# A change to a kernel

A Trainium2 kernel in Tile for eight cores. Each change is traced through the code before it is run; then its result is given, and at the end why.

## The inputs

From the reference program:

~~~python
D_MODEL = 1024
BATCH = 1
SEQ = 512
DEPTH = 2
F32 = jnp.float32
N_MIXERS = 4
N_META = 16
EXPAND = 2
D_INNER = EXPAND * D_MODEL
RMS_EPS = 1e-6
LN_EPS = 1e-5
ROPE_THETA = 10000.0
Q_BLOCK = 128
HY_SHORT = 3
HY_EMB = 33
HY_BANDS = (HY_EMB - 1) // 2
HY_HIDDEN = 64
HY_SHORT_DECAY_PCT = 0.3
HY_LONG_DECAY_PCT = 1.5
HY_DECAY_TARGET = 1e-2
HY_FILTER_EPS = 1e-6
DA_HEAD_DIM = 64
DA_V_DIM = 2 * DA_HEAD_DIM
DA_HEADS = D_INNER // DA_V_DIM
DA_QK = DA_HEADS * 2 * DA_HEAD_DIM
DA_NORM_EPS = 1e-5
GDN_HEAD_DIM = 128
GDN_V_HEADS = D_INNER // GDN_HEAD_DIM
GDN_K_HEADS = GDN_V_HEADS // 2
GDN_QK = GDN_K_HEADS * GDN_HEAD_DIM
GDN_SHORT = 3
GDN_CHUNK = 64
CF_WIDTH = 31
N_A = (DEPTH + 3) // N_MIXERS
N_B = (DEPTH + 2) // N_MIXERS
N_C = (DEPTH + 1) // N_MIXERS
N_D = DEPTH // N_MIXERS
kernel_name = "hybrid_bidir_interleaved_encoder"
~~~

## The kernel

This version passes the check below. Parts that the changes do not touch are left out, as marked.

~~~python
import contextlib
import math
import numpy as np
import ml_dtypes
from concourse import mybir
import concourse.bass as bass
AF = mybir.ActivationFunctionType
OP = mybir.AluOpType
AX = mybir.AxisListType
BF = mybir.dt.bfloat16
F32 = mybir.dt.float32
GROUPS = [list(range(8))]
T = 528
NM = 16
NX = 512
NFFT = 2 * T
NF = T + 1
D = 1024
CH = 256
LAM_INIT = 0.8 - 0.6 * math.exp(-0.3)
# ... lines 21 to 26 left out
def _tables():
    bf = ml_dtypes.bfloat16
    idx = np.arange(NF, dtype=np.int64)
    ang = 2.0 * np.pi * ((idx[:, None] * idx[None, :]) % NFFT) / NFFT
    cs = np.stack([np.cos(ang), np.sin(ang)], axis=1)
    main = np.ascontiguousarray(cs[:512].reshape(4, 128, 2, NF).transpose(1, 0, 2, 3)).astype(bf)
    tail = np.ascontiguousarray(cs[512:]).astype(bf)
    tl = np.linspace(0.0, 1.0, T, dtype=np.float32)[:, None].astype(np.float64)
    w = 2.0 * math.pi * np.arange(T)[:, None] / T
    bands = np.linspace(1e-4, 15.0, 16, dtype=np.float32)[None, :].astype(np.float64)
    z = np.concatenate([tl, np.cos(bands * w), -np.sin(bands * w)], axis=1).T
    z2 = np.concatenate([
        np.concatenate([z[:, 0:256], z[:, 512:528]], axis=1),
        np.concatenate([z[:, 256:512], z[:, 512:528]], axis=1)], axis=0).astype(np.float32)
    mx = math.log(1e-2) / 0.3
    mn = math.log(1e-2) / 1.5
    deltas = np.abs(np.linspace(mn, mx, 2048, dtype=np.float32)).astype(np.float32)[None, :]
    pc = np.zeros((128, 10), np.float32)
    wf = np.full(640, 2.0 / NFFT)
    wf[0] = 1.0 / NFFT
    wf[528] = 1.0 / NFFT
    tpad = np.zeros(640)
    tpad[:T] = tl[:, 0]
    for k in range(5):
        pc[:, k] = -tpad[k * 128:(k + 1) * 128]
        pc[:, 5 + k] = wf[k * 128:(k + 1) * 128]
    order = np.concatenate([np.concatenate([16 + r * 64 + np.arange(64), 2 * r + np.arange(2)]) for r in range(8)])
    inv = 10000.0 ** (-np.arange(0, 64, 2, dtype=np.float64) / 64)
    a = order[None, :] * inv[:, None]
# ... lines 56 to 88 stand in the diff
    with tc.sbuf_pool(name="cst", bufs=1) as cst, tc.psum_pool(name="mm", bufs=3) as pmm, \
            tc.psum_pool(name="sm", bufs=2) as psm:
        def mm_tile(shape, dt=F32):
            return pmm.tile(shape, dt, name="mmt", tag="mmt")
        def sm_tile(shape, dt=F32):
            return psm.tile(shape, dt, name="smt", tag="smt")
        hp = stack.enter_context(tc.sbuf_pool(name="hy", bufs=1))
# ... lines 96 to 104 stand in the diff
        prow = cst.tile([128, 128], BF, name="prow")
        delb = hp.tile([128, CH], F32, name="delb")
# ... lines 107 to 148 stand in the diff
        ssl = bass.ds(spid * CH, CH)
        wsrc = ins["hy_w_in"][0].rearrange("(k p) (s c) -> s p k c", p=128, s=4)
        def load_win(s):
            for hk in range(2):
                SP.dma_start(out=win[:, s, 4 * hk:4 * hk + 4, :], in_=wsrc[s, :, 4 * hk:4 * hk + 4, ssl])
        load_win(2)
        load_win(1)
        for k in range(4):
            SP.dma_start(out=tab[:, k, :, :], in_=d_main[:, k, :, :])
        SP.dma_start(out=tabt[:], in_=d_tail[:])
# ... lines 159 to 161 left out
        SP.dma_start(out=hown[0:64, :], in_=x[0, bass.ds(spid * 64, 64), :])
        SP.dma_start(out=hown[64:66, :], in_=ins["meta"][bass.ds(spid * 2, 2), :])
        wout = cst.tile([128, 2, D], BF, name="wout")
        SP.dma_start(out=wout[:], in_=ins["hy_w_out"][0].rearrange("(k p) n -> p k n", p=128))
        dwin = cst.tile([128, 4, 8, CH], BF, name="dwin")
        dsrc = ins["da_w_in"][0].rearrange("(k p) (s c) -> s p k c", p=128, s=4)
        for s in range(4):
            for hk in range(2):
                SP.dma_start(out=dwin[:, s, 4 * hk:4 * hk + 4, :], in_=dsrc[s, :, 4 * hk:4 * hk + 4, ssl])
        rope = cst.tile([128, 2080], BF, name="rope")
        SP.dma_start(out=rope[:], in_=d_rope[:])
        dwout = cst.tile([128, 2, D], BF, name="dwout")
# ... lines 174 to 187 stand in the diff
        V.tensor_copy(out=par[:], in_=prp[:])
        def col(r):
# ... lines 190 to 195 stand in the diff
        V.tensor_copy(out=w23f[:], in_=w23b[:])
        fsc = hp.tile([128, 4], F32, name="fsc")
        V.tensor_scalar_mul(fsc[:, 3:4], col(R_FR), 1.0 / (2.0 * math.pi))
        for i in range(3):
            V.tensor_tensor(fsc[:, i:i + 1], fsc[:, 3:4], col(R_B1 + i), OP.mult)
        hd_prev = None
        hdn3 = hp.tile([128, 272], BF, name="hdn3")
# ... lines 203 to 209 stand in the diff
            k_ = hp.tile([128, 272], F32, name=f"fk{i}")
            V.tensor_scalar(a_[:], ps[:], fsc[:, 3:4], fsc[:, i:i + 1], OP.mult, OP.add)
            V.tensor_scalar(k_[:], a_[:], MAGIC, MAGIC, OP.add, OP.subtract)
# ... lines 213 to 247 stand in the diff
        hcol = [(0, 0), (0, 128), (1, 0), (1, 128), (0, 256)]
        for k in range(5):
            n = 128 if k < 4 else NM
            h, c0 = hcol[k]
            ps = sm_tile([128, 2, CH])
            PE.matmul(ps[:n].rearrange("p a b -> p (a b)"), lhsT=hdn3[64 * h:64 * h + 64, c0:c0 + n],
                      rhs=w4[64 * h:64 * h + 64].rearrange("p a b -> p (a b)"), start=True, stop=True)
# ... lines 255 to 275 left out
        def proj(w, s, h, dst):
            for hf in range(2):
                for k in range(8):
                    PE.matmul(dst[:, hf, 0:264], lhsT=w[:, s, k, h * 128:(h + 1) * 128],
                              rhs=yT[:, k, hf * 264:(hf + 1) * 264], start=(k == 0), stop=(k == 7))
        ub = {}
        st = {}
        def stream(s, h, eng):
            ps = mm_tile([128, 2, 512])
            proj(win, s, h, ps)
            u = hp.tile([128, 530], BF, name=f"u{s}{h}")
            P.memset(u[:, 0:1], 0.0)
            P.memset(u[:, 529:530], 0.0)
            A.activation(u[:, 1:529].rearrange("p (a b) -> p a b", a=2), ps[:, :, 0:264], AF.Identity,
                         bias=col(R_BIN + 2 * s + h))
            c = hp.tile([128, T], BF, name=f"c{s}{h}")
            w = [col(R_CW + 6 * j + 2 * s + h) for j in range(3)]
            V.tensor_scalar(c[:], u[:, 1:529], w[1], col(R_CB + 2 * s + h), OP.mult, OP.add)
            V.scalar_tensor_tensor(c[:], u[:, 0:528], w[0], c[:], OP.mult, OP.add)
            V.scalar_tensor_tensor(c[:], u[:, 2:530], w[2], c[:], OP.mult, OP.add)
            st[s, h] = c
        vx = [None, None]
        vxs = [None, None]
        vxT = hp.tile([128, 5, CH], BF, name="vxT")
        vps = None
        for h in range(2):
            stream(2, h, V)
# ... lines 303 to 327 left out
        for f in range(5):
# ... lines 329 to 339 left out
            V.tensor_tensor(pa[:m], vs[:m], Hs[:m, f, 0, :].unsqueeze(1).broadcast_to([m, 2, CH]), OP.mult)
            V.tensor_tensor(pb[:m], vs[:m], Hs[:m, f, 1, :].unsqueeze(1).broadcast_to([m, 2, CH]), OP.mult)
            V.tensor_tensor(Y[:m, f, 0], pa[:m, 0], pb[:m, 1], OP.subtract)
            V.tensor_tensor(Y[:m, f, 1], pa[:m, 1], pb[:m, 0], OP.add)
        gate = [None, None]
        for h in range(2):
            stream(0, h, V)
# ... lines 347 to 353 stand in the diff
        yg = cst.tile([128, 2, 8, 66], BF, name="yg")
        for h in range(2):
            ps = mm_tile([128, 2, 512])
            for hf in range(2):
                i = 0
                for f in range(5):
# ... lines 360 to 364 left out
            cv = hp.tile([128, T], BF, name=f"cv{h}")
            V.scalar_tensor_tensor(cv[:].rearrange("p (a b) -> p a b", a=2), ps[:, :, 0:264], rn[:, h:h + 1],
                                   vxs[h][:].rearrange("p (a b) -> p a b", a=2), OP.mult, OP.add)
            V.tensor_tensor(yg[:, h, :, 0:64], cv[:, NM:T].rearrange("p (r t) -> p r t", r=8),
                            gate[h][:, NM:T].rearrange("p (r t) -> p r t", r=8), OP.mult)
            V.tensor_tensor(yg[:, h, :, 64:66], cv[:, 0:NM].rearrange("p (r t) -> p r t", r=8),
# ... lines 371 to 376 stand in the diff
            PE.transpose(pshT[:, k, :], hown[:, k * 128:(k + 1) * 128], ident[:66, :66])
        V.tensor_copy(out=hT[:], in_=pshT[:])
        g1 = dp.tile([128, 8, 66], BF, name="g1")
# ... lines 380 to 386 stand in the diff
                j = 4 * q + jj
                ps = mm_tile([128, 2, 512])
                for hf in range(2):
                    for h in range(2):
                        PE.matmul(ps[:, hf, 0:264], lhsT=wout[:, h, j * 128:(j + 1) * 128],
# ... lines 392 to 501 stand in the diff
            A.activation(raw[:].rearrange("p (a b) -> p a b", a=2), ps[:, :, 0:264], AF.Copy)
            pv = sm_tile([128, 5, 128], BF)
            for k in range(5):
                n = 128 if k < 4 else NM
                PE.transpose(pv[:n, k, :], raw[:, k * 128:k * 128 + n], ident)
# ... lines 507 to 598 stand in the diff
~~~

## The check

Each version is built for the chip and then run in the instruction-level simulator with its race detector on. The run must end, and the outputs must be finite and agree with the reference within bounds. A version can fail by a data race, a semaphore race, a deadlock, NaN or inf, wrong values, a read of memory that it has not written, or a refusal by the build. The simulator fills memory that was never written with NaN and refuses most reads of bytes that still belong to an earlier tile. Tile gives a tile its slot at its first write; tiles of one tag take their slots in the order in which the code first writes them, while other ready work may be reordered; a deadlock over slots is found when the kernel is built.

## Change 1, to the kernel above

~~~diff
--- before.py
+++ after.py
@@ -56,33 +56,52 @@
     c, s = np.cos(a), np.sin(a)
     cosk = np.concatenate([c, c, c, c], axis=0)
     sink = np.concatenate([-s, s, -s, s], axis=0)
-    xcols = np.concatenate([r * 66 + np.arange(64) for r in range(8)])
+    xcols = np.concatenate([r * 66 + b * 16 + np.arange(16) for b in range(4) for r in range(8)])
     cosq, sinq = cosk[:, xcols] * 0.125, sink[:, xcols] * 0.125
     rope = np.concatenate([cosk, sink, cosq, sinq], axis=1).astype(bf)
     ident = np.eye(128)
     perm = np.zeros((128, 128))
     for p in range(128):
         perm[p ^ 32, p] = 1.0
-    fold = np.zeros((128, 128))
+    pi = np.arange(128)
+    fold = (pi[:, None] % 32 == pi[None, :] % 32).astype(np.float32)
+    sel = np.zeros((128, 2, 32))
     for p in range(128):
-        fold[p, p % 64] = 1.0
-        fold[p, p % 64 + 64] = 1.0
-    mats = np.concatenate([ident, perm, np.ones((128, 128))], axis=1).astype(bf)
-    return main, tail, z2, deltas, pc, rope, mats, fold.astype(np.float32)
+        for b in range(2):
+            sel[p, b, b * 16 + p % 16] = 1.0
+    mats = np.concatenate([ident, perm, np.ones((128, 128)), sel.reshape(128, 64)], axis=1).astype(bf)
+    cf = np.zeros((128, 10 + 128 + 272), np.float32)
+    cf[:, 0:10] = pc
+    cf[:, 10:138] = fold
+    cf[:66, 138:] = z2
+    return main, tail, deltas, cf, rope, mats
 def kernel(tc, ins, outs):
     nc = tc.nc
     V, A, P, PE, SP = nc.vector, nc.scalar, nc.gpsimd, nc.tensor, nc.sync
     out = outs[0]
     ins = {k: v[tuple(slice(None) for _ in v.shape)] for k, v in ins.items()}
-    main_np, tail_np, z2_np, del_np, pc_np, rope_np, mats_np, fold_np = _tables()
+    main_np, tail_np, del_np, cf_np, rope_np, mats_np = _tables()
     d_main = nc.inline_tensor(main_np, name="c_dft")
     d_tail = nc.inline_tensor(tail_np, name="c_dftt")
-    d_z2 = nc.inline_tensor(z2_np, name="c_z2")
     d_del = nc.inline_tensor(del_np, name="c_del")
-    d_pc = nc.inline_tensor(pc_np, name="c_pc")
+    d_cf = nc.inline_tensor(cf_np, name="c_cf")
     d_rope = nc.inline_tensor(rope_np, name="c_rope")
     d_mats = nc.inline_tensor(mats_np, name="c_mats")
-    d_fold = nc.inline_tensor(fold_np, name="c_fold")
+    phase = {"pre": None, "acts": []}
+    def nosync(frm, to, why):
+        tc.add_manual_dep(frm, to.name, mybir.DependencyInfo(mybir.DependencyClass.NoSync, mybir.DependencyReason.SCHED_ONLY), reason=why)
+    def table(name):
+        pre = A.preload_act_table_set(name).ins
+        if phase["pre"] is not None:
+            nosync(pre, phase["pre"], "table order")
+        for i in phase["acts"]:
+            nosync(pre, i, "table order")
+        phase["pre"], phase["acts"] = pre, []
+    def tact(*args, **kw):
+        i = A.activation(*args, **kw).ins
+        nosync(i, phase["pre"], "table order")
+        phase["acts"].append(i)
+        return i
     spid = SP.partition_id()
     apid = A.partition_id()
     stack = contextlib.ExitStack()
@@ -96,9 +115,8 @@
         x = ins["x"]
         xt = hp.tile([128, 4, D], BF, name="xt")
         xm = hp.tile([NM, D], BF, name="xm")
-        mats = cst.tile([128, 384], BF, name="mats")
-        pc = cst.tile([128, 10], F32, name="pc")
-        z2 = hp.tile([66, 272], F32, name="z2")
+        mats = cst.tile([128, 448], BF, name="mats")
+        cf = cst.tile([128, 410], F32, name="cf")
         w1b = hp.tile([66, 128], BF, name="w1b")
         w23b = hp.tile([128, 2, 128], BF, name="w23b")
         w4 = hp.tile([128, 2, CH], BF, name="w4")
@@ -107,42 +125,39 @@
         V.memset(w1b[:], 0.0)
         V.memset(w23b[:], 0.0)
         V.memset(prow[:], 0.0)
+        R_B1, R_FR, R_NPRE, R_NPOST, R_SUB = 0, 3, 4, 20, 36
+        R_BIN, R_CW, R_CB, R_SK = 40, 48, 66, 72
         SP.dma_start(out=xm[:], in_=ins["meta"])
         for a in range(4):
             SP.dma_start(out=xt[:, a, :], in_=x[0, a * 128:(a + 1) * 128, :])
-        A.dma_start(out=z2[:], in_=d_z2[:])
-        for h in range(2):
-            A.dma_start(out=w1b[33 * h:33 * h + 33, 64 * h:64 * h + 64], in_=ins["hy_f_w1"][0])
-        R_B1, R_B2, R_B3, R_FR, R_NPRE, R_NPOST, R_SUB = 0, 1, 2, 3, 4, 20, 36
-        R_BIN, R_CW, R_CB, R_SK = 40, 48, 66, 72
-        for r, nme in ((R_B1, "hy_f_b1"), (R_B2, "hy_f_b2"), (R_B3, "hy_f_b3"), (R_FR, "hy_f_freq")):
-            for h in range(2):
-                A.dma_start(out=prow[r:r + 1, 64 * h:64 * h + 64], in_=ins[nme])
-        A.dma_start(out=pc[:], in_=d_pc[:])
-        A.dma_start(out=prow[R_NPRE:R_NPRE + 16, :], in_=ins["norm_pre"].rearrange("l (k p) -> (l k) p", p=128))
+        bsl = bass.ds(apid * CH, CH)
         A.dma_start(out=mats[:], in_=d_mats[:])
-        for h in range(2):
-            A.dma_start(out=w23b[64 * h:64 * h + 64, 0, 64 * h:64 * h + 64], in_=ins["hy_f_w2"][0])
-            A.dma_start(out=w23b[64 * h:64 * h + 64, 1, 64 * h:64 * h + 64], in_=ins["hy_f_w3"][0])
-        A.dma_start(out=prow[R_NPOST:R_NPOST + 16, :], in_=ins["norm_post"].rearrange("l (k p) -> (l k) p", p=128))
-        A.dma_start(out=prow[R_SUB:R_SUB + 1, :], in_=ins["da_subln"])
-        bsl = bass.ds(apid * CH, CH)
-        for s in range(4):
-            A.dma_start(out=prow[R_BIN + 2 * s:R_BIN + 2 * s + 2, :],
-                        in_=ins["hy_b_in"].rearrange("o (s c) -> (o s) c", s=4)[s, bsl].rearrange("(h p) -> h p", p=128))
+        A.dma_start(out=prow[R_BIN:R_BIN + 8, :].rearrange("(s h) p -> s h p", s=4),
+                    in_=ins["hy_b_in"].rearrange("o (s c) -> (o s) c", s=4)[:, bsl].rearrange("s (h p) -> s h p", p=128))
         for j in range(3):
-            for s in range(3):
-                r = R_CW + 6 * j + 2 * s
-                A.dma_start(out=prow[r:r + 2, :],
-                            in_=ins["hy_conv_w"].rearrange("o j (s c) -> (o j) s c", s=3)[j, s, bsl].rearrange("(h p) -> h p", p=128))
-        for s in range(3):
-            A.dma_start(out=prow[R_CB + 2 * s:R_CB + 2 * s + 2, :],
-                        in_=ins["hy_conv_b"].rearrange("o (s c) -> (o s) c", s=3)[s, bsl].rearrange("(h p) -> h p", p=128))
+            A.dma_start(out=prow[R_CW + 6 * j:R_CW + 6 * j + 6, :].rearrange("(s h) p -> s h p", s=3),
+                        in_=ins["hy_conv_w"][0, j].rearrange("(s c) -> s c", s=3)[:, bsl].rearrange("s (h p) -> s h p", p=128))
+        A.dma_start(out=prow[R_CB:R_CB + 6, :].rearrange("(s h) p -> s h p", s=3),
+                    in_=ins["hy_conv_b"].rearrange("o (s c) -> (o s) c", s=3)[:, bsl].rearrange("s (h p) -> s h p", p=128))
         A.dma_start(out=prow[R_SK:R_SK + 2, :], in_=ins["hy_skip"][0, bsl].rearrange("(h p) -> h p", p=128))
         A.dma_start(out=delb[:], in_=d_del[0:1, bsl].broadcast_to([128, CH]))
         for h in range(2):
             A.dma_start(out=w4[64 * h:64 * h + 64, :, :],
                         in_=ins["hy_f_w4"][0].rearrange("k (d c) -> k d c", d=2)[:, :, bsl])
+        for r, nme in ((0, "hy_f_b1"), (1, "hy_f_b2"), (2, "hy_f_b3"), (3, "hy_f_freq")):
+            P.dma_start(out=prow[r:r + 1, :].rearrange("r (h k) -> r h k", h=2), in_=ins[nme].unsqueeze(1).broadcast_to([1, 2, 64]))
+        P.dma_start(out=prow[R_NPRE:R_NPRE + 16, :], in_=ins["norm_pre"].rearrange("l (k p) -> (l k) p", p=128))
+        P.dma_start(out=prow[R_NPOST:R_NPOST + 16, :], in_=ins["norm_post"].rearrange("l (k p) -> (l k) p", p=128))
+        P.dma_start(out=prow[R_SUB:R_SUB + 1, :], in_=ins["da_subln"])
+        P.dma_start(out=cf[:], in_=d_cf[:])
+        for h in range(2):
+            P.dma_start(out=w1b[33 * h:33 * h + 33, 64 * h:64 * h + 64], in_=ins["hy_f_w1"][0])
+        for h in range(2):
+            P.dma_start(out=w23b[64 * h:64 * h + 64, 0, 64 * h:64 * h + 64], in_=ins["hy_f_w2"][0])
+            P.dma_start(out=w23b[64 * h:64 * h + 64, 1, 64 * h:64 * h + 64], in_=ins["hy_f_w3"][0])
+        pc = cf[:, 0:10]
+        fold = cf[:, 10:138]
+        z2 = cf[0:66, 138:410]
         win = hp.tile([128, 4, 8, CH], BF, name="win")
         tab = hp.tile([128, 4, 2, NF], BF, name="tab")
         tabt = hp.tile([17, 2, NF], BF, name="tabt")
@@ -174,14 +189,14 @@
         SP.dma_start(out=dwout[:], in_=ins["da_w_out"][0].rearrange("(k p) n -> p k n", p=128))
         lamb = cst.tile([128, 4, 64], BF, name="lamb")
         SP.dma_start(out=lamb[:], in_=ins["da_lambda"].rearrange("o a b -> o (a b)").broadcast_to([128, 256]).rearrange("p (a b) -> p a b", a=4))
-        gpf = cst.tile([128, 512], BF, name="gpf")
-        for h in range(2):
-            SP.dma_start(out=gpf[64 * h:64 * h + 64, :], in_=ins["norm_post"][1:2, 512 * h:512 * h + 512].broadcast_to([64, 512]))
-        fold = cst.tile([128, 128], F32, name="fold")
-        SP.dma_start(out=fold[:], in_=d_fold[:])
+        gpf = cst.tile([128, 256], BF, name="gpf")
+        for g in range(4):
+            SP.dma_start(out=gpf[32 * g:32 * g + 32, :], in_=ins["norm_post"][1:2, 256 * g:256 * g + 256].broadcast_to([32, 256]))
         ident = mats[:, 0:128]
         perm = mats[:, 128:256]
         ones = mats[:, 256:384]
+        sel = mats[:, 384:448].rearrange("p (b t) -> p b t", b=2)
+        table("natural_log_exp_and_others")
         prp = sm_tile([128, 128], BF)
         PE.transpose(prp[:], prow[:], ident)
         par = cst.tile([128, 128], F32, name="par")
@@ -190,6 +205,39 @@
             return par[:, r:r + 1]
         eps6 = cst.tile([128, 1], F32, name="eps6")
         V.memset(eps6[:], 1e-6)
+        gfull = hp.tile([128, 8, 128], BF, name="gfull")
+        P.tensor_copy(out=gfull[:], in_=par[:, R_NPRE:R_NPRE + 8].unsqueeze(2).broadcast_to([128, 8, 128]))
+        yT = hp.tile([128, 8, T], BF, name="yT")
+        sst = hp.tile([128, 5], F32, name="sst")
+        rst = hp.tile([128, 5], F32, name="rst")
+        V.memset(sst[:], 1.0)
+        junk = hp.tile([128, D], BF, name="junk")
+        junk2 = hp.tile([128, D], BF, name="junk2")
+        xn = hp.tile([128, 5, D], BF, name="xn")
+        for grp in ((0, 1, 2), (3, 4)):
+            for a in grp:
+                n = NM if a == 0 else 128
+                src = xm[:] if a == 0 else xt[:, a - 1, :]
+                if a % 2 == 0:
+                    A.activation(junk[:n], src, AF.Square, accum_out=sst[:n, a:a + 1])
+                else:
+                    V.scalar_tensor_tensor(junk2[:n], src, 1.0, src, OP.mult, OP.mult, accum_out=sst[:n, a:a + 1])
+            gs = slice(grp[0], grp[-1] + 1)
+            tact(rst[:, gs], sst[:, gs], AF.Ln, bias=eps6[:], scale=1.0 / D)
+            tact(rst[:, gs], rst[:, gs], AF.Exp, scale=-0.5)
+            for a in grp:
+                n = NM if a == 0 else 128
+                src = xm[:] if a == 0 else xt[:, a - 1, :]
+                V.tensor_scalar(xn[:n, a, :], src, rst[:n, a:a + 1], None, OP.mult)
+                ps = sm_tile([128, 8, 128], BF)
+                for k in range(8):
+                    PE.transpose(ps[:, k, 0:n], xn[:n, a, k * 128:(k + 1) * 128], ident[:n, :n])
+                c0 = 0 if a == 0 else NM + (a - 1) * 128
+                V.tensor_tensor(yT[:, :, c0:c0 + n], ps[:, :, 0:n], gfull[:, :, 0:n], OP.mult)
+        decay = hp.tile([128, 5, CH], F32, name="decay")
+        for k in range(5):
+            tact(decay[:, k, :], delb[:], AF.Exp, scale=pc[:, k:k + 1])
+        table("silu_and_others")
         w1f = hp.tile([66, 128], F32, name="w1f")
         w23f = hp.tile([128, 2, 128], F32, name="w23f")
         V.tensor_copy(out=w1f[:], in_=w1b[:])
@@ -203,7 +251,7 @@
         for i in range(3):
             ps = sm_tile([128, 272])
             if i == 0:
-                PE.matmul(ps[:], lhsT=w1f[:], rhs=z2[:], start=True, stop=True)
+                PE.matmul(ps[:], lhsT=w1f[:], rhs=z2, start=True, stop=True)
             else:
                 PE.matmul(ps[:], lhsT=w23f[:, i - 1, :], rhs=hd_prev[:], start=True, stop=True)
             a_ = hp.tile([128, 272], F32, name=f"fa{i}")
@@ -213,35 +261,9 @@
             V.tensor_tensor(a_[:], a_[:], k_[:], OP.subtract)
             if i < 2:
                 hd_prev = hp.tile([128, 272], F32, name=f"fh{i}")
-                A.activation(hd_prev[:], a_[:], AF.Sin, scale=2.0 * math.pi * (1.0 - 2.0 ** -21))
+                tact(hd_prev[:], a_[:], AF.Sin, scale=2.0 * math.pi * (1.0 - 2.0 ** -21))
             else:
-                A.activation(hdn3[:], a_[:], AF.Sin, scale=2.0 * math.pi * (1.0 - 2.0 ** -21))
-        gfull = hp.tile([128, 8, 128], BF, name="gfull")
-        P.tensor_copy(out=gfull[:], in_=par[:, R_NPRE:R_NPRE + 8].unsqueeze(2).broadcast_to([128, 8, 128]))
-        yT = hp.tile([128, 8, T], BF, name="yT")
-        sst = hp.tile([128, 5], F32, name="sst")
-        rst = hp.tile([128, 5], F32, name="rst")
-        junk = hp.tile([128, D], BF, name="junk")
-        junk2 = hp.tile([128, D], BF, name="junk2")
-        xn = hp.tile([128, 5, D], BF, name="xn")
-        for a in (4, 0, 1, 2, 3):
-            n = NM if a == 4 else 128
-            src = xm[:] if a == 4 else xt[:, a, :]
-            if a in (0, 2, 4):
-                A.activation(junk[:n], src, AF.Square, accum_out=sst[:n, a:a + 1])
-            else:
-                V.scalar_tensor_tensor(junk2[:n], src, 1.0, src, OP.mult, OP.mult, accum_out=sst[:n, a:a + 1])
-            A.activation(rst[:n, a:a + 1], sst[:n, a:a + 1], AF.Ln, bias=eps6[:n], scale=1.0 / D)
-            A.activation(rst[:n, a:a + 1], rst[:n, a:a + 1], AF.Exp, scale=-0.5)
-            V.tensor_scalar(xn[:n, a, :], src, rst[:n, a:a + 1], None, OP.mult)
-            ps = sm_tile([128, 8, 128], BF)
-            for k in range(8):
-                PE.transpose(ps[:, k, 0:n], xn[:n, a, k * 128:(k + 1) * 128], ident[:n, :n])
-            c0 = 0 if a == 4 else NM + a * 128
-            V.tensor_tensor(yT[:, :, c0:c0 + n], ps[:, :, 0:n], gfull[:, :, 0:n], OP.mult)
-        decay = hp.tile([128, 5, CH], F32, name="decay")
-        for k in range(5):
-            A.activation(decay[:, k, :], delb[:], AF.Exp, scale=pc[:, k:k + 1])
+                tact(hdn3[:], a_[:], AF.Sin, scale=2.0 * math.pi * (1.0 - 2.0 ** -21))
         filt = hp.tile([128, 5, 2, CH], BF, name="filt")
         fab = hp.tile([128, 5, 2, CH], BF, name="fab")
         hsd = hp.tile([128, 5, 2, CH], BF, name="hsd")
@@ -347,7 +369,7 @@
             ps = mm_tile([128, 2, 512])
             proj(win, 3, h, ps)
             sz = hp.tile([128, T], BF, name=f"sz{h}")
-            A.activation(sz[:].rearrange("p (a b) -> p a b", a=2), ps[:, :, 0:264], AF.Silu, bias=col(R_BIN + 6 + h))
+            tact(sz[:].rearrange("p (a b) -> p a b", a=2), ps[:, :, 0:264], AF.Silu, bias=col(R_BIN + 6 + h))
             g_ = hp.tile([128, T], BF, name=f"g{h}")
             V.tensor_tensor(g_[:], sz[:], st[0, h][:], OP.mult)
             gate[h] = g_
@@ -371,6 +393,7 @@
                             gate[h][:, 0:NM].rearrange("p (r t) -> p r t", r=8), OP.mult)
         stack.close()
         dp = stack.enter_context(tc.sbuf_pool(name="da", bufs=1, reuse_waits="tile"))
+        table("natural_log_exp_and_others")
         hT = dp.tile([128, 8, 66], BF, name="hT")
         pshT = sm_tile([128, 8, 66], BF)
         for k in range(8):
@@ -380,7 +403,31 @@
         P.tensor_copy(out=g1[:], in_=par[:, R_NPOST:R_NPOST + 8].unsqueeze(2).broadcast_to([128, 8, 66]))
         g2 = dp.tile([128, 8, 66], BF, name="g2")
         P.tensor_copy(out=g2[:], in_=par[:, R_NPRE + 8:R_NPRE + 16].unsqueeze(2).broadcast_to([128, 8, 66]))
-        ym = dp.tile([128, 8, 66], F32, name="ym")
+        hsq = dp.tile([128, 8, 66], BF, name="hsq")
+        A.activation(hsq[:], hT[:], AF.Square)
+        hg2 = dp.tile([128, 8, 66], BF, name="hg2")
+        V.tensor_tensor(hg2[:], hT[:], g2[:], OP.mult)
+        psv = sm_tile([128, 66])
+        for k in range(8):
+            PE.matmul(psv[:], lhsT=ones, rhs=hsq[:, k, :], start=(k == 0), stop=(k == 7))
+        shh = dp.tile([128, 66], F32, name="shh")
+        V.tensor_scalar(shh[:], psv[:], 1.0 / D, 1e-6, OP.mult, OP.add)
+        lt = dp.tile([128, 2, 64], F32, name="lt")
+        V.tensor_tensor(lt[:], lamb[:].rearrange("p (a b) d -> p a b d", b=2)[:, :, 0, :],
+                        lamb[:].rearrange("p (a b) d -> p a b d", b=2)[:, :, 1, :], OP.mult)
+        l2 = dp.tile([128, 2], F32, name="l2")
+        V.tensor_reduce(l2[:], lt[:], AX.X, OP.add)
+        tact(l2[:], l2[:], AF.Exp)
+        nlam = dp.tile([128, 1], F32, name="nlam")
+        V.tensor_tensor(nlam[:], l2[:, 1:2], l2[:, 0:1], OP.subtract)
+        V.tensor_scalar_add(nlam[:], nlam[:], -LAM_INIT)
+        slv = dp.tile([128, 1], F32, name="slv")
+        V.tensor_scalar_mul(slv[:], col(R_SUB), 1.0 - LAM_INIT)
+        av = dp.tile([128, 8, 66], BF, name="av")
+        ag2 = dp.tile([128, 8, 66], BF, name="ag2")
+        ysq = dp.tile([128, 8, 66], BF, name="ysq")
+        prd = dp.tile([128, 2, 8, 66], BF, name="prd")
+        rins = []
         for q in range(2):
             pout = dp.tile([128, 8, 4, 66], BF, name=f"po{q}")
             for jj in range(4):
@@ -392,110 +439,121 @@
                                   rhs=yg[:, h, 4 * hf:4 * hf + 4, :], start=(h == 0), stop=(h == 1))
                 src = ps[:, :, 0:264].rearrange("p a (r t) -> p a r t", r=4)
                 dst = pout[:, :, jj, :].rearrange("p (a r) t -> p a r t", a=2)
-                for hf in range(2):
-                    if hf == 0:
-                        A.activation(dst[:, hf], src[:, hf], AF.Copy)
-                    else:
-                        V.tensor_copy(out=dst[:, hf], in_=src[:, hf])
+                A.activation(dst[:, 0], src[:, 0], AF.Copy)
+                V.tensor_copy(out=dst[:, 1], in_=src[:, 1])
             rin = dp.tile([128, 8, 264], BF, name=f"ri{q}")
             with tc.collective(replica_groups=GROUPS, shared_outs=[rin[:]], sems=1) as cc:
                 (recv,) = cc.sems
                 inc = cc.remote_dma_broadcast_einops(rin[:], pout[:].rearrange("p s j t -> p s (j t)"), remote_sem=recv,
                                                      rearrange="R p S f -> S p R f")
                 cc.wait_inc(recv, inc, acquire=[rin[:]])
-            r4 = dp.tile([128, 4, 264], BF, name=f"r4{q}")
-            r2 = dp.tile([128, 2, 264], BF, name=f"r2{q}")
-            V.tensor_tensor(r4[:], rin[:, 0:4], rin[:, 4:8], OP.add)
-            V.tensor_tensor(r2[:], r4[:, 0:2], r4[:, 2:4], OP.add)
-            V.tensor_tensor(ym[:, 4 * q:4 * q + 4, :].rearrange("p j t -> p (j t)"), r2[:, 0], r2[:, 1], OP.add)
-        def token_rs(src, nm):
-            sq = dp.tile([128, 8, 66], BF, name="sq" + nm)
-            A.activation(sq[:], src, AF.Square)
-            ps = sm_tile([128, 66])
+            rins.append(rin)
+        pst = sm_tile([128, 3, 66])
+        for q in range(2):
+            jq = slice(4 * q, 4 * q + 4)
+            ps = mm_tile([128, 2, 512])
+            yv = ps[:, 0, 0:264].rearrange("p (j t) -> p j t", j=4)
+            for r in range(8):
+                PE.matmul(ps[:, 0, 0:264], lhsT=ident, rhs=rins[q][:, r, :], start=(r == 0), stop=(r == 7))
+            V.tensor_tensor(av[:, jq], yv, g1[:, jq], OP.mult)
+            A.activation(ysq[:, jq], yv, AF.Square)
+            V.tensor_tensor(prd[:, 0, jq], av[:, jq], hT[:, jq], OP.mult)
+            A.activation(prd[:, 1, jq], av[:, jq], AF.Square)
+            V.tensor_tensor(ag2[:, jq], av[:, jq], g2[:, jq], OP.mult)
+            for j in range(4 * q, 4 * q + 4):
+                PE.matmul(pst[:, 0, :], lhsT=ones, rhs=ysq[:, j, :], start=(j == 0), stop=(j == 7))
+            for i in range(2):
+                for j in range(4 * q, 4 * q + 4):
+                    PE.matmul(pst[:, 1 + i, :], lhsT=ones, rhs=prd[:, i, j, :], start=(j == 0), stop=(j == 7))
+        rs1 = dp.tile([128, 66], F32, name="rs1")
+        rs2 = dp.tile([128, 66], F32, name="rs2")
+        rc = dp.tile([128, 66], F32, name="rc")
+        t1 = dp.tile([128, 66], F32, name="mt1")
+        tact(rs1[:], pst[:, 0, :], AF.Ln, bias=eps6[:], scale=1.0 / D)
+        tact(rs1[:], rs1[:], AF.Exp, scale=-0.5)
+        V.tensor_tensor(t1[:], rs1[:], pst[:, 2, :], OP.mult)
+        V.scalar_tensor_tensor(t1[:], pst[:, 1, :], 2.0, t1[:], OP.mult, OP.add)
+        V.tensor_tensor(t1[:], t1[:], rs1[:], OP.mult)
+        V.scalar_tensor_tensor(t1[:], t1[:], 1.0 / D, shh[:], OP.mult, OP.add)
+        tact(rs2[:], t1[:], AF.Ln)
+        tact(rs2[:], rs2[:], AF.Exp, scale=-0.5)
+        V.tensor_tensor(rc[:], rs1[:], rs2[:], OP.mult)
+        y2 = dp.tile([128, 8, 66], BF, name="y2")
+        y2b = dp.tile([128, 8, 66], BF, name="y2b")
+        evs = []
+        for q in range(2):
+            jq = slice(4 * q, 4 * q + 4)
+            V.tensor_tensor(y2b[:, jq], hg2[:, jq], rs2[:].unsqueeze(1).broadcast_to([128, 4, 66]), OP.mult)
+            V.tensor_tensor(y2[:, jq], ag2[:, jq], rc[:].unsqueeze(1).broadcast_to([128, 4, 66]), OP.mult)
+            V.tensor_tensor(y2[:, jq], y2[:, jq], y2b[:, jq], OP.add)
+            y2q = y2[:, jq].rearrange("p k t -> p (k t)")
+            ev = dp.tile([128, 8, 4, 66], BF, name=f"ev{q}")
+            with tc.collective(replica_groups=GROUPS, shared_outs=[ev[:]], sems=1) as cc:
+                (recv,) = cc.sems
+                inc = cc.remote_dma_broadcast_einops(ev[:].rearrange("p r k t -> p r (k t)"), y2q,
+                                                     remote_sem=recv, repeat="R p f -> S p R f")
+                cc.wait_inc(recv, inc, acquire=[ev[:]])
+            evs.append(ev)
+        h1b = dp.tile([128, 8, 66], BF, name="h1b")
+        V.tensor_tensor(h1b[:], av[:], rs1[:].unsqueeze(1).broadcast_to([128, 8, 66]), OP.mult)
+        V.tensor_tensor(h1b[:], h1b[:], hT[:], OP.add)
+        psh = sm_tile([128, 2, 256], BF)
+        for u in range(2):
             for k in range(8):
-                PE.matmul(ps[:], lhsT=ones, rhs=sq[:, k, :], start=(k == 0), stop=(k == 7))
-            r_ = dp.tile([128, 66], F32, name="rs" + nm)
-            A.activation(r_[:], ps[:], AF.Ln, bias=eps6[:], scale=1.0 / D)
-            A.activation(r_[:], r_[:], AF.Exp, scale=-0.5)
-            return r_
-        rs1 = token_rs(ym[:], "a")
-        yg1 = dp.tile([128, 8, 66], F32, name="yg1")
-        V.tensor_tensor(yg1[:], ym[:], g1[:], OP.mult)
-        V.tensor_tensor(yg1[:], yg1[:], rs1[:].unsqueeze(1).broadcast_to([128, 8, 66]), OP.mult)
-        h1 = dp.tile([128, 8, 66], F32, name="h1")
-        V.tensor_tensor(h1[:], yg1[:], hT[:], OP.add)
-        rs2 = token_rs(h1[:], "b")
-        hg = dp.tile([128, 8, 66], F32, name="hg")
-        V.tensor_tensor(hg[:], h1[:], g2[:], OP.mult)
-        y2 = dp.tile([128, 8, 66], BF, name="y2")
-        V.tensor_tensor(y2[:], hg[:], rs2[:].unsqueeze(1).broadcast_to([128, 8, 66]), OP.mult)
-        ev = dp.tile([128, 8, 8, 66], BF, name="ev")
-        with tc.collective(replica_groups=GROUPS, shared_outs=[ev[:]], sems=1) as cc:
-            (recv,) = cc.sems
-            inc = cc.remote_dma_broadcast_einops(ev[:].rearrange("p r k t -> p r (k t)"), y2[:].rearrange("p k t -> p (k t)"),
-                                                 remote_sem=recv, repeat="R p f -> S p R f")
-            cc.wait_inc(recv, inc, acquire=[ev[:]])
-        h1b = dp.tile([128, 8, 66], BF, name="h1b")
-        P.tensor_copy(out=h1b[:], in_=h1[:])
-        psh = sm_tile([128, 4, 128], BF)
-        for k in range(8):
-            dh = k // 4
-            PE.transpose(psh[64 * dh:64 * dh + 64, k % 4, :], h1b[:, k, 0:64], ident)
-        h1t = dp.tile([128, 512], BF, name="h1t")
-        A.activation(h1t[:], psh[:].rearrange("p a b -> p (a b)"), AF.Copy)
-        lt = dp.tile([128, 2, 64], F32, name="lt")
-        V.tensor_tensor(lt[:], lamb[:].rearrange("p (a b) d -> p a b d", b=2)[:, :, 0, :],
-                        lamb[:].rearrange("p (a b) d -> p a b d", b=2)[:, :, 1, :], OP.mult)
-        l2 = dp.tile([128, 2], F32, name="l2")
-        V.tensor_reduce(l2[:], lt[:], AX.X, OP.add)
-        A.activation(l2[:], l2[:], AF.Exp)
-        nlam = dp.tile([128, 1], F32, name="nlam")
-        V.tensor_tensor(nlam[:], l2[:, 1:2], l2[:, 0:1], OP.subtract)
-        V.tensor_scalar_add(nlam[:], nlam[:], -LAM_INIT)
-        slv = dp.tile([128, 1], F32, name="slv")
-        V.tensor_scalar_mul(slv[:], col(R_SUB), 1.0 - LAM_INIT)
+                g = k // 2
+                PE.transpose(psh[32 * g:32 * g + 32, u, (k % 2) * 128:(k % 2) * 128 + 128], h1b[:, k, 32 * u:32 * u + 32], ident)
+        h1t = dp.tile([128, 2, 256], BF, name="h1t")
+        V.tensor_copy(out=h1t[:], in_=psh[:])
+        table("silu_and_others")
         qT = dp.tile([128, 2, NX], BF, name="qT")
         kT = dp.tile([128, 2, T], BF, name="kT")
         vN = dp.tile([128, 2, 5, 128], BF, name="vN")
         szq = dp.tile([128, 2, NX], BF, name="szq")
         def projx(s, h, dst):
             for k in range(8):
-                PE.matmul(dst, lhsT=dwin[:, s, k, h * 128:(h + 1) * 128], rhs=ev[:, :, k, 0:64],
+                PE.matmul(dst, lhsT=dwin[:, s, k, h * 128:(h + 1) * 128], rhs=evs[k // 4][:, :, k % 4, 0:64],
                           start=(k == 0), stop=(k == 7))
         def proja(s, h, dst):
             for hf in range(2):
                 for k in range(8):
                     PE.matmul(dst[:, hf, 0:264], lhsT=dwin[:, s, k, h * 128:(h + 1) * 128],
-                              rhs=ev[:, 4 * hf:4 * hf + 4, k, :], start=(k == 0), stop=(k == 7))
+                              rhs=evs[k // 4][:, 4 * hf:4 * hf + 4, k % 4, :], start=(k == 0), stop=(k == 7))
         def rope_apply(raw, n, cos, sin, dst, nm):
             t1 = dp.tile([128, n], BF, name="t1" + nm)
             t2 = dp.tile([128, n], BF, name="t2" + nm)
-            V.tensor_tensor(t1[:], raw[:], cos, OP.mult)
-            nb = [(0, min(n, 512))] + ([(512, n)] if n > 512 else [])
-            ps = mm_tile([128, 2, 512], F32)
-            flat = ps[:].rearrange("p a b -> p (a b)")
-            for lo, hi in nb:
-                PE.matmul(flat[:, lo:hi], lhsT=perm, rhs=raw[:, lo:hi], start=True, stop=True)
-            V.tensor_tensor(t2[:], flat[:, 0:n], sin, OP.mult)
-            V.tensor_tensor(dst, t1[:], t2[:], OP.add)
-        for h in range(2):
+            P.tensor_tensor(t1[:], raw[:], cos, OP.mult)
+            ps = mm_tile([128, 2, 512])
+            hn = n // 2
+            for i in range(2):
+                PE.matmul(ps[:, i, 0:hn], lhsT=perm, rhs=raw[:, i * hn:i * hn + hn], start=True, stop=True)
+            V.tensor_tensor(t2[:].rearrange("p (a b) -> p a b", a=2), ps[:, :, 0:hn], sin.rearrange("p (a b) -> p a b", a=2), OP.mult)
+            if dst.shape[1] == n:
+                V.tensor_tensor(dst, t1[:], t2[:], OP.add)
+            else:
+                raise ValueError
+        def perm_view(ap):
+            return ap.rearrange("p (b r t) -> p r b t", b=4, r=8)
+        def nat_view(ap):
+            return ap.rearrange("p (r b t) -> p r b t", b=4, r=8)
+        def do_k(h):
             ps = mm_tile([128, 2, 512])
             proja(1, h, ps)
             raw = dp.tile([128, T], BF, name=f"kr{h}")
             A.activation(raw[:].rearrange("p (a b) -> p a b", a=2), ps[:, :, 0:264], AF.Copy)
             rope_apply(raw, T, rope[:, 0:528], rope[:, 528:1056], kT[:, h, :], f"k{h}")
+        def do_q(h):
             ps = mm_tile([128, 2, 512])
             projx(0, h, ps[:, 0, :])
             raw = dp.tile([128, NX], BF, name=f"qr{h}")
-            A.activation(raw[:], ps[:, 0, :], AF.Copy)
+            A.activation(perm_view(raw[:]), nat_view(ps[:, 0, :]), AF.Copy)
             rope_apply(raw, NX, rope[:, 1056:1568], rope[:, 1568:2080], qT[:, h, :], f"q{h}")
-        for h in range(2):
+        def do_z(h):
             ps = mm_tile([128, 2, 512])
             projx(3, h, ps[:, 0, :])
             sg = dp.tile([128, NX], BF, name=f"sg{h}")
-            A.activation(sg[:], ps[:, 0, :], AF.Silu)
+            tact(perm_view(sg[:]), nat_view(ps[:, 0, :]), AF.Silu)
             V.tensor_scalar(szq[:, h, :], sg[:], slv[:], None, OP.mult)
-        for h in range(2):
+        def do_v(h):
             ps = mm_tile([128, 2, 512])
             proja(2, h, ps)
             raw = dp.tile([128, T], BF, name=f"vr{h}")
@@ -507,92 +565,114 @@
             V.tensor_copy(out=vN[:, h, 0:4, :], in_=pv[:, 0:4, :])
             V.tensor_copy(out=vN[:NM, h, 4, :], in_=pv[:NM, 4, :])
         oT = dp.tile([128, 2, NX], BF, name="oT")
-        with tc.sbuf_pool(name="att", bufs=3) as att:
-            for qi in range(4):
+        att = stack.enter_context(tc.sbuf_pool(name="att", bufs=3))
+        units = {}
+        def scores(qi, h):
+            nm_ = att.tile([128, 2], F32, name="nm")
+            sm_ = att.tile([128, 2], F32, name="sums")
+            pr = [None, None]
+            scs = [mm_tile([128, 1024]) for _ in range(2)]
+            for lo, hi in ((0, 512), (512, 528)):
+                for m in range(2):
+                    PE.matmul(scs[m][:, lo:hi], lhsT=qT[64 * m:64 * m + 64, h, qi * 128:(qi + 1) * 128],
+                              rhs=kT[64 * m:64 * m + 64, h, lo:hi], start=True, stop=True)
+            for m in range(2):
+                V.tensor_reduce(nm_[:, m:m + 1], scs[m][:, 0:T], AX.X, OP.max, negate=True)
+                pr[m] = att.tile([128, T], BF, name=f"pr{m}")
+                tact(pr[m][:], scs[m][:, 0:T], AF.Exp, bias=nm_[:, m:m + 1], accum_out=sm_[:, m:m + 1])
+            cc_ = att.tile([128, 1], F32, name="cc")
+            V.reciprocal(cc_[:], sm_[:, 1:2])
+            V.scalar_tensor_tensor(cc_[:], cc_[:], nlam[:], sm_[:, 0:1], OP.mult, OP.mult)
+            cb = att.tile([128, T], BF, name="cb")
+            V.scalar_tensor_tensor(cb[:], pr[1][:], cc_[:], pr[0][:], OP.mult, OP.add)
+            units[qi, h] = (sm_, cb)
+        def values(qi, h):
+            sm_, cb = units[qi, h]
+            pt = sm_tile([128, 5, 128], BF)
+            for k in range(5):
+                n = 128 if k < 4 else NM
+                PE.transpose(pt[:n, k, :], cb[:, k * 128:k * 128 + n], ident)
+            pts = att.tile([128, 5, 128], BF, name="pts")
+            A.activation(pts[:, 0:4, :], pt[:, 0:4, :], AF.Copy)
+            V.tensor_copy(out=pts[:NM, 4, :], in_=pt[:NM, 4, :])
+            po = sm_tile([128, 128])
+            for k in range(5):
+                n = 128 if k < 4 else NM
+                PE.matmul(po[:], lhsT=pts[:n, k, :], rhs=vN[:n, h, k, :], start=(k == 0), stop=(k == 4))
+            ss = att.tile([128, 1], F32, name="ss")
+            jk = att.tile([128, 128], BF, name="jk")
+            A.activation(jk[:], po[:], AF.Square, accum_out=ss[:])
+            e_ = att.tile([128, 1], F32, name="e_")
+            V.scalar_tensor_tensor(e_[:], sm_[:, 0:1], 1e-5, sm_[:, 0:1], OP.mult, OP.mult)
+            V.scalar_tensor_tensor(e_[:], ss[:], 1.0 / 128.0, e_[:], OP.mult, OP.add)
+            tact(e_[:], e_[:], AF.Ln)
+            tact(e_[:], e_[:], AF.Exp, scale=-0.5)
+            on = att.tile([128, 128], BF, name="on")
+            V.tensor_scalar(on[:], po[:], e_[:], None, OP.mult)
+            pot = sm_tile([128, 128], BF)
+            PE.transpose(pot[:], on[:], ident)
+            V.tensor_tensor(oT[:, h, qi * 128:(qi + 1) * 128], pot[:], szq[:, h, qi * 128:(qi + 1) * 128], OP.mult)
+        fos = [dp.tile([128, 2, D], BF, name=f"fo{u}") for u in range(2)]
+        def outproj(qi):
+            u, b = qi // 2, qi % 2
+            ps = mm_tile([128, 2, 512])
+            for dh in range(2):
                 for h in range(2):
-                    nm_ = att.tile([128, 2], F32, name="nm")
-                    sm_ = att.tile([128, 2], F32, name="sums")
-                    pr = [None, None]
-                    scs = [mm_tile([128, 1024]) for _ in range(2)]
-                    for lo, hi in ((0, 512), (512, 528)):
-                        for m in range(2):
-                            PE.matmul(scs[m][:, lo:hi], lhsT=qT[64 * m:64 * m + 64, h, qi * 128:(qi + 1) * 128],
-                                      rhs=kT[64 * m:64 * m + 64, h, lo:hi], start=True, stop=True)
-                    for m in range(2):
-                        V.tensor_reduce(nm_[:, m:m + 1], scs[m][:, 0:T], AX.X, OP.max, negate=True)
-                        pr[m] = att.tile([128, T], BF, name=f"pr{m}")
-                        A.activation(pr[m][:], scs[m][:, 0:T], AF.Exp, bias=nm_[:, m:m + 1], accum_out=sm_[:, m:m + 1])
-                    cc_ = att.tile([128, 1], F32, name="cc")
-                    V.reciprocal(cc_[:], sm_[:, 1:2])
-                    V.scalar_tensor_tensor(cc_[:], cc_[:], nlam[:], sm_[:, 0:1], OP.mult, OP.mult)
-                    cb = att.tile([128, T], BF, name="cb")
-                    V.scalar_tensor_tensor(cb[:], pr[1][:], cc_[:], pr[0][:], OP.mult, OP.add)
-                    pt = sm_tile([128, 5, 128], BF)
-                    for k in range(5):
-                        n = 128 if k < 4 else NM
-                        PE.transpose(pt[:n, k, :], cb[:, k * 128:k * 128 + n], ident)
-                    pts = att.tile([128, 5, 128], BF, name="pts")
-                    A.activation(pts[:, 0:4, :], pt[:, 0:4, :], AF.Copy)
-                    V.tensor_copy(out=pts[:NM, 4, :], in_=pt[:NM, 4, :])
-                    po = sm_tile([128, 128])
-                    for k in range(5):
-                        n = 128 if k < 4 else NM
-                        PE.matmul(po[:], lhsT=pts[:n, k, :], rhs=vN[:n, h, k, :], start=(k == 0), stop=(k == 4))
-                    ss = att.tile([128, 1], F32, name="ss")
-                    jk = att.tile([128, 128], BF, name="jk")
-                    A.activation(jk[:], po[:], AF.Square, accum_out=ss[:])
-                    e_ = att.tile([128, 1], F32, name="e_")
-                    V.scalar_tensor_tensor(e_[:], sm_[:, 0:1], 1e-5, sm_[:, 0:1], OP.mult, OP.mult)
-                    V.scalar_tensor_tensor(e_[:], ss[:], 1.0 / 128.0, e_[:], OP.mult, OP.add)
-                    A.activation(e_[:], e_[:], AF.Ln)
-                    A.activation(e_[:], e_[:], AF.Exp, scale=-0.5)
-                    on = att.tile([128, 128], BF, name="on")
-                    V.tensor_scalar(on[:], po[:], e_[:], None, OP.mult)
-                    pot = sm_tile([128, 128], BF)
-                    PE.transpose(pot[:], on[:], ident)
-                    V.tensor_tensor(oT[:, h, qi * 128:(qi + 1) * 128], pot[:], szq[:, h, qi * 128:(qi + 1) * 128], OP.mult)
-        fo = dp.tile([128, 8, 512], BF, name="fo")
-        for s in range(8):
-            ps = mm_tile([128, 2, 512])
-            for h in range(2):
-                for dh in range(2):
-                    PE.matmul(ps[64 * dh:64 * dh + 64, 0, :], lhsT=oT[:, h, s * 64:(s + 1) * 64],
-                              rhs=dwout[:, h, dh * 512:(dh + 1) * 512], start=(h == 0), stop=(h == 1),
-                              tile_position=(0, 64 * dh), skip_group_check=True)
-            if s % 2 == 0:
-                A.activation(fo[:, s, :], ps[:, 0, :], AF.Copy)
-            else:
-                V.tensor_copy(out=fo[:, s, :], in_=ps[:, 0, :])
-        fi = dp.tile([128, 8, 512], BF, name="fi")
-        with tc.collective(replica_groups=GROUPS, shared_outs=[fi[:]], sems=1) as cc:
-            (recv,) = cc.sems
-            inc = cc.remote_dma_broadcast_einops(fi[:], fo[:], remote_sem=recv, rearrange="R p S f -> S p R f")
-            cc.wait_inc(recv, inc, acquire=[fi[:]])
-        r4 = dp.tile([128, 4, 512], BF, name="fr4")
-        r2 = dp.tile([128, 2, 512], BF, name="fr2")
-        yf = dp.tile([128, 512], F32, name="yf")
-        V.tensor_tensor(r4[:], fi[:, 0:4], fi[:, 4:8], OP.add)
-        V.tensor_tensor(r2[:], r4[:, 0:2], r4[:, 2:4], OP.add)
-        V.tensor_tensor(yf[:], r2[:, 0], r2[:, 1], OP.add)
-        fss = dp.tile([128, 1], F32, name="fss")
-        fjk = dp.tile([128, 512], BF, name="fjk")
-        A.activation(fjk[:], yf[:], AF.Square, accum_out=fss[:])
-        psf = sm_tile([128, 1])
-        PE.matmul(psf[:], lhsT=fold[:], rhs=fss[:], start=True, stop=True)
-        fr = dp.tile([128, 1], F32, name="fr")
-        A.activation(fr[:], psf[:], AF.Ln, bias=eps6[:], scale=1.0 / D)
-        A.activation(fr[:], fr[:], AF.Exp, scale=-0.5)
-        yfg = dp.tile([128, 512], F32, name="yfg")
-        V.tensor_tensor(yfg[:], yf[:], gpf[:], OP.mult)
-        fin = dp.tile([128, 512], BF, name="fin")
-        V.scalar_tensor_tensor(fin[:], yfg[:], fr[:], h1t[:], OP.mult, OP.add)
-        fa = dp.tile([128, 8, 512], BF, name="fall")
-        with tc.collective(replica_groups=GROUPS, shared_outs=[fa[:]], sems=1) as cc:
-            (recv,) = cc.sems
-            inc = cc.remote_dma_broadcast_einops(fa[:], fin[:], remote_sem=recv, repeat="R p f -> S p R f")
-            cc.wait_inc(recv, inc, acquire=[fa[:]])
-        for dh in range(2):
-            (SP if dh == 0 else A).dma_start(
-                out=out[0, :, dh * 512:(dh + 1) * 512].rearrange("(r t) f -> t r f", r=8),
-                in_=fa[64 * dh:64 * dh + 64])
+                    PE.matmul(ps[:, dh, :], lhsT=oT[:, h, qi * 128:(qi + 1) * 128],
+                              rhs=dwout[:, h, dh * 512:(dh + 1) * 512], start=(h == 0), stop=(h == 1))
+            A.activation(fos[u][:, b, 0:512], ps[:, 0, :], AF.Copy)
+            V.tensor_copy(out=fos[u][:, b, 512:1024], in_=ps[:, 1, :])
+        def finish(u):
+            fi = dp.tile([128, 2, D], BF, name=f"fi{u}")
+            with tc.collective(replica_groups=GROUPS, shared_outs=[fi[:]], sems=1) as cc:
+                (recv,) = cc.sems
+                inc = cc.remote_dma_broadcast_einops(fi[:].rearrange("p b d -> p (b d)"), fos[u][:].rearrange("p b d -> p (b d)"),
+                                                     remote_sem=recv, rearrange="R (S t) f -> S (R t) f")
+                cc.wait_inc(recv, inc, acquire=[fi[:]])
+            ps = sm_tile([128, 256])
+            for g in range(4):
+                for b in range(2):
+                    PE.matmul(ps[32 * g:32 * g + 32, :], lhsT=sel[:, b, :], rhs=fi[:, b, g * 256:(g + 1) * 256],
+                              start=(b == 0), stop=(b == 1), tile_position=(0, 32 * g), skip_group_check=True)
+            fss = dp.tile([128, 1], F32, name=f"fss{u}")
+            fjk = dp.tile([128, 256], BF, name=f"fjk{u}")
+            A.activation(fjk[:], ps[:], AF.Square, accum_out=fss[:])
+            yfg = dp.tile([128, 256], F32, name=f"yfg{u}")
+            V.tensor_tensor(yfg[:], ps[:], gpf[:], OP.mult)
+            psf = sm_tile([128, 1])
+            PE.matmul(psf[:], lhsT=fold, rhs=fss[:], start=True, stop=True)
+            fr = dp.tile([128, 1], F32, name=f"fr{u}")
+            tact(fr[:], psf[:], AF.Ln, bias=eps6[:], scale=1.0 / D)
+            tact(fr[:], fr[:], AF.Exp, scale=-0.5)
+            fin = dp.tile([128, 256], BF, name=f"fin{u}")
+            V.scalar_tensor_tensor(fin[:], yfg[:], fr[:], h1t[:, u, :], OP.mult, OP.add)
+            fa = dp.tile([128, 8, 256], BF, name=f"fa{u}")
+            with tc.collective(replica_groups=GROUPS, shared_outs=[fa[:]], sems=1) as cc:
+                (recv,) = cc.sems
+                inc = cc.remote_dma_broadcast_einops(fa[:], fin[:], remote_sem=recv, repeat="R p f -> S p R f")
+                cc.wait_inc(recv, inc, acquire=[fa[:]])
+            for g in range(4):
+                (SP if g % 2 == 0 else A).dma_start(
+                    out=out[0].rearrange("(r u t) d -> u t r d", r=8, u=2)[u, :, :, 256 * g:256 * g + 256],
+                    in_=fa[32 * g:32 * g + 32])
+        do_z(0)
+        do_z(1)
+        table("natural_log_exp_and_others")
+        do_k(0)
+        do_q(0)
+        scores(0, 0)
+        do_k(1)
+        do_q(1)
+        scores(0, 1)
+        do_v(0)
+        do_v(1)
+        order = [(q, h) for q in range(4) for h in range(2)]
+        for i, (q, h) in enumerate(order):
+            if i + 2 < 8:
+                scores(*order[i + 2])
+            values(q, h)
+            if h == 1:
+                outproj(q)
+                if q % 2 == 1:
+                    finish(q // 2)
         stack.close()
~~~

### Trace

1. The hunks, in order.
- Tables: query rope columns reordered to (b, r, t); `fold` becomes mod 32; new `sel`; pc, fold and z2 packed into `cf` [128,410].
- `nosync`, `table`, `tact`: ordering edges on the scalar queue.
- Loads: `mats` grows to 448; `prow` rows come in fewer DMAs, some on the gpsimd queue; `gpf` is [128,256].
- The norm block moves earlier and its tiles are renumbered, with `sst` and `rst` handled by groups.
- Filter and gate activations become `tact`.
- Layer 2 start: `hsq`, `hg2`, `psv`, `shh`, and lambda moved up.
- Received partial sums are reduced on the PE in an `mm` tile; statistics go to `pst = sm_tile([128, 3, 66])`.
- The gather is split into `ev0` and `ev1`; `h1t` becomes [128,2,256].
- Projections and rope become functions, with q and z in permuted order.
- Attention is split into `scores` and `values`; `fos`, `fi`, `finish(u)` and the output work in two halves.

2. Packed constants. `cf[:66, 138:] = z2` fills 272 columns, and 138+272 = 410. `pc`, `fold` and `z2` are views of the `cf` that `P.dma_start(out=cf[:], ...)` fills. The names are bound before `decay` and the filter matmul use them. `sel.reshape(128, 64)` brings mats to 128·3+64 = 448, matching the tile. Nothing is left unwritten.

3. The `prow` loads. `prow[R_BIN:R_BIN + 8, :].rearrange("(s h) p -> s h p", s=4)` has dims of 2 rows ×4, 1 row ×2 and 1 ×128. The second dim steps whole partitions. The Trainium skill's DMA page says that such an SBUF-side pattern builds and runs but applies the later step inside the partition named by dim 0, except through a DGE shape register. On that reading row R_BIN+1 is not filled; it keeps the zeros of `V.memset(prow[:], 0.0)`, and the bytes land past the row. Whether the lowering here uses the exempt form or splits the DMA is not shown. This stays a possible wrong-value fault.

4. Early norm. Group (0,1,2): a=0 has n=16 and writes `sst[:16, 0:1]`. `tact(rst[:, gs], sst[:, gs], ...)` reads all 128 rows. Rows 16..127 of column 0 hold 1.0 from `V.memset(sst[:], 1.0)`, so they are written and positive. Group (3,4) is full. Column starts are 0, 16, 144, 272, 400, and the last ends at 528. Closed.

5. Activation ordering. Could the edges form a cycle? `pre` is ordered after the previous `pre` and the acts of its phase, and each `tact` after its own `pre`; all point backwards in code. In layer 2, Silu z comes before `table("natural_log_exp_and_others")`, and its `ev` inputs depend only on the earlier Ln/Exp phase. No cycle.

6. PSUM slots. `mm` has 3 slots × 2 banks and `sm` 2 × 1, 8 banks in all. `psv` is consumed by `shh`; `pst` then holds one sm slot until t1 has been formed. In `values`, `pt`, `po` and `pot` rotate over two slots; `pot` waits for the copies out of `pt`, which do not need `pot`. `scores(i+2)` takes two mm tiles, freed by reductions and Exp that do not wait on the `values` call written after them. No wait cycle appears.

7. The reduction. For q=0, eight matmuls with `lhsT=ident` go to `ps[:, 0, 0:264]`, r=0 starting and r=7 stopping: one group, 1056 bytes, one bank. The next tile belongs to q=1. This sum is sound.

8. `pst` holds 3·66·4 = 792 bytes, so three column ranges share one bank: bytes 0–263, 264–527 and 528–791. Can their groups stay open together? By hand for q=0:
- `PE.matmul(pst[:, 0, :], lhsT=ones, rhs=ysq[:, j, :], start=(j == 0), stop=(j == 7))` with j=0 starts, and j=1,2,3 add. Column range 0 holds the sum over j=0..3.
- For i=0, range 1 at j=0 has start=True. The Trainium skill's PSUM page states that a starting matmul clears the written bits of the whole 2 KiB bank in the quadrants it writes. Range 0 keeps data but loses its bits. Range 1 then adds j=1..3.
- For i=1, range 2 at j=0 starts and clears the bits of ranges 0 and 1. Range 2 adds j=1..3.

9. For q=1 every start is False.
- Range 0, j=4: bit clear, so it overwrites the sum of j=0..3 and sets the bit; j=5,6,7 add. Result: j=4..7 only.
- Range 1, j=4: the same, j=4..7 only.
- Range 2, j=4: bit set, so it adds. Result: all eight.
Does program order change this? PE matmuls complete in program order, and ysq and prd of q=1 need the second received buffer. In the written order the starts of ranges 1 and 2 come after the q=0 chunks of range 0 and before the q=1 chunks. No memset or all-bank seed stands between them.

10. Consequence. `tact(rs1[:], pst[:, 0, :], AF.Ln, bias=eps6[:], scale=1.0 / D)` divides half the channels' square sum by 1024, so rs1 is about √2 too large. `h1b` uses av·rs1, and y2 uses rc = rs1·rs2 with rs2 also off. Both the residual and the attention input carry it. Could Ln see a negative? t1 is (2·rs1·half-dot + rs1²·full |a|²)/D + |h|²/D + 1e-6; the half-dot is bounded by |a||h|, so it stays positive. Values stay finite.

11. Finishing path. Block qi holds tokens 16·qi+t of each rank r. "R (S t) f -> S (R t) f" gives partition 16R+t; `sel` sums over R into row 16b+t, token 32u+16b+t. `h1b[:, k, 32 * u:32 * u + 32]` matches. The column tiles 0, 32, 64, 96 are distinct quadrants with b innermost, so each group closes before the next. `fold` mod 32 sums the four 256-column parts. First trip u=0, last u=1: consistent.

12. Weighed: the lost partial sums of steps 8–9 follow from the printed lines on the written order, while step 3 is only possible. There may be a check on matmul groups, hinted by `skip_group_check`, but its behaviour is not shown. The forecast is finite outputs with a wrong first-layer normalisation.

Verdict before the run: it gives wrong values (chance of passing: 6 in 100).

### Result

The version read memory that it had not written, or went out of bounds.

~~~text
concourse.bass_interp.WorkerFailure: Worker process crashed during simulation: 1 (exit code 1), 2 (exit code 1), 3 (exit code 1), 4 (exit code 1), 5 (exit code 1), 6 (exit code 1), 7 (exit code 1), 8 (exit code 1)
Worker 1 raised ValueError: prow_117: access pattern [[256, 4], [1, 256]] at element offset 5120, with 2-byte elements, spans bytes [0, 512) of each partition, counted from the tensor's first byte there, but the tensor's bytes there are [0, 256). On trn2 a run past the end does not wrap into the next partition: it lands on whatever is allocated after the tensor in the same one. Keep the access inside the tensor, or allocate one tensor that covers the whole range
(The other workers' errors are in this exception's `raised`, and on stderr.)
~~~

## Why change 1 failed

Another version passed the same check. Against the failing version (the hunks that bear on the fault; one other is left out):

~~~diff
--- before.py
+++ after.py
@@ -132,13 +132,14 @@
             SP.dma_start(out=xt[:, a, :], in_=x[0, a * 128:(a + 1) * 128, :])
         bsl = bass.ds(apid * CH, CH)
         A.dma_start(out=mats[:], in_=d_mats[:])
-        A.dma_start(out=prow[R_BIN:R_BIN + 8, :].rearrange("(s h) p -> s h p", s=4),
-                    in_=ins["hy_b_in"].rearrange("o (s c) -> (o s) c", s=4)[:, bsl].rearrange("s (h p) -> s h p", p=128))
-        for j in range(3):
-            A.dma_start(out=prow[R_CW + 6 * j:R_CW + 6 * j + 6, :].rearrange("(s h) p -> s h p", s=3),
-                        in_=ins["hy_conv_w"][0, j].rearrange("(s c) -> s c", s=3)[:, bsl].rearrange("s (h p) -> s h p", p=128))
-        A.dma_start(out=prow[R_CB:R_CB + 6, :].rearrange("(s h) p -> s h p", s=3),
-                    in_=ins["hy_conv_b"].rearrange("o (s c) -> (o s) c", s=3)[:, bsl].rearrange("s (h p) -> s h p", p=128))
+        bsh = [bass.ds(apid * CH + 128 * h, 128) for h in range(2)]
+        for h in range(2):
+            A.dma_start(out=prow[R_BIN + 4 * h:R_BIN + 4 * h + 4, :],
+                        in_=ins["hy_b_in"].rearrange("o (s c) -> (o s) c", s=4)[:, bsh[h]])
+            A.dma_start(out=prow[R_CW + 9 * h:R_CW + 9 * h + 9, :],
+                        in_=ins["hy_conv_w"][0].rearrange("j (s c) -> (j s) c", s=3)[:, bsh[h]])
+            A.dma_start(out=prow[R_CB + 3 * h:R_CB + 3 * h + 3, :],
+                        in_=ins["hy_conv_b"].rearrange("o (s c) -> (o s) c", s=3)[:, bsh[h]])
         A.dma_start(out=prow[R_SK:R_SK + 2, :], in_=ins["hy_skip"][0, bsl].rearrange("(h p) -> h p", p=128))
         A.dma_start(out=delb[:], in_=d_del[0:1, bsl].broadcast_to([128, CH]))
         for h in range(2):
@@ -309,10 +310,10 @@
             P.memset(u[:, 0:1], 0.0)
             P.memset(u[:, 529:530], 0.0)
             A.activation(u[:, 1:529].rearrange("p (a b) -> p a b", a=2), ps[:, :, 0:264], AF.Identity,
-                         bias=col(R_BIN + 2 * s + h))
+                         bias=col(R_BIN + 4 * h + s))
             c = hp.tile([128, T], BF, name=f"c{s}{h}")
-            w = [col(R_CW + 6 * j + 2 * s + h) for j in range(3)]
-            V.tensor_scalar(c[:], u[:, 1:529], w[1], col(R_CB + 2 * s + h), OP.mult, OP.add)
+            w = [col(R_CW + 9 * h + 3 * j + s) for j in range(3)]
+            V.tensor_scalar(c[:], u[:, 1:529], w[1], col(R_CB + 3 * h + s), OP.mult, OP.add)
             V.scalar_tensor_tensor(c[:], u[:, 0:528], w[0], c[:], OP.mult, OP.add)
             V.scalar_tensor_tensor(c[:], u[:, 2:530], w[2], c[:], OP.mult, OP.add)
             st[s, h] = c
@@ -369,7 +370,7 @@
             ps = mm_tile([128, 2, 512])
             proj(win, 3, h, ps)
             sz = hp.tile([128, T], BF, name=f"sz{h}")
-            tact(sz[:].rearrange("p (a b) -> p a b", a=2), ps[:, :, 0:264], AF.Silu, bias=col(R_BIN + 6 + h))
+            tact(sz[:].rearrange("p (a b) -> p a b", a=2), ps[:, :, 0:264], AF.Silu, bias=col(R_BIN + 4 * h + 3))
             g_ = hp.tile([128, T], BF, name=f"g{h}")
             V.tensor_tensor(g_[:], sz[:], st[0, h][:], OP.mult)
             gate[h] = g_
@@ -456,15 +456,12 @@
             for r in range(8):
                 PE.matmul(ps[:, 0, 0:264], lhsT=ident, rhs=rins[q][:, r, :], start=(r == 0), stop=(r == 7))
             V.tensor_tensor(av[:, jq], yv, g1[:, jq], OP.mult)
-            A.activation(ysq[:, jq], yv, AF.Square)
-            V.tensor_tensor(prd[:, 0, jq], av[:, jq], hT[:, jq], OP.mult)
-            A.activation(prd[:, 1, jq], av[:, jq], AF.Square)
+            A.activation(prd[:, 0, jq], yv, AF.Square)
+            V.tensor_tensor(prd[:, 1, jq], av[:, jq], hT[:, jq], OP.mult)
+            A.activation(prd[:, 2, jq], av[:, jq], AF.Square)
             V.tensor_tensor(ag2[:, jq], av[:, jq], g2[:, jq], OP.mult)
             for j in range(4 * q, 4 * q + 4):
-                PE.matmul(pst[:, 0, :], lhsT=ones, rhs=ysq[:, j, :], start=(j == 0), stop=(j == 7))
-            for i in range(2):
-                for j in range(4 * q, 4 * q + 4):
-                    PE.matmul(pst[:, 1 + i, :], lhsT=ones, rhs=prd[:, i, j, :], start=(j == 0), stop=(j == 7))
+                PE.matmul(pst[:], lhsT=ones, rhs=prd[:, :, j, :], start=(j == 0), stop=(j == 7))
         rs1 = dp.tile([128, 66], F32, name="rs1")
         rs2 = dp.tile([128, 66], F32, name="rs2")
         rc = dp.tile([128, 66], F32, name="rc")
~~~

The message names `prow`, element offset 5120 and the pattern [[256, 4], [1, 256]]. With 128 elements to a row, 5120 is row 40, which is `R_BIN`. So the access is the destination `prow[R_BIN:R_BIN + 8, :].rearrange("(s h) p -> s h p", s=4)`. Its dims are s (step 256, count 4), h (step 128, count 2) and p (step 1, count 128). Dims h and p merge into one run of 256 elements, 512 bytes, while a row of `prow` has 256 bytes.

The deciding rule is in the Trainium skill's DMA page and in the message: only dim 0 moves across partitions, and later steps run on inside that partition. The h=1 half of each bias therefore does not reach rows 41, 43, 45 and 47. The `R_CW` and `R_CB` loads have the same form.

The repair loads each h with a plain row range, such as `prow[R_BIN + 4 * h:R_BIN + 4 * h + 4, :]`, takes its source through `bsh[h]`, and renumbers the readers to `R_BIN + 4 * h + s`, `R_CW + 9 * h + 3 * j + s`, `R_CB + 3 * h + s` and `R_BIN + 4 * h + 3`. The rows stay 40–47, 48–65 and 66–71. This cures the fault.

A chip would be harmed as well: the DMA page records, as measured on trn2, that such a pattern builds, runs and writes unrelated SBUF bytes.

The trace in hindsight. Step 3 reached the right lines and the right rule, then left them as "a possible wrong-value fault" because "Whether the lowering here uses the exempt form or splits the DMA is not shown". The exemption was not tested against the code. The destination `prow[R_BIN:R_BIN + 8, :]` has constant rows; only the source carries `bsl`. Merging h and p by hand gives 512 bytes against a 256-byte row, an access outside the tensor. The check fails on such an access as soon as it is met, before any output can be compared.

Step 12 then ranked the statistics fault above it, although these loads come far earlier on every schedule.

The arithmetic of steps 8 and 9 recounts correctly: 792 bytes in one bank, with ranges 0 and 1 left holding only j=4..7. The failing run did not get that far, so this fault is not run. The passing version does not have it: `PE.matmul(pst[:], lhsT=ones, rhs=prd[:, :, j, :], ...)` keeps all three ranges in one group with a single start.

To carry over. When several small DMAs into an SBUF tile are fused through a rearranged destination, write out its [step, count] list: only dim 0 may step rows, and the remaining dims must end within one row's bytes. Rank such an out-of-bounds load ahead of a later wrong sum.
